# A change to a kernel

A Trainium2 kernel in raw Bass. Each change is traced through the code before it is run; then its result is given, and at the end why.

## The inputs

From the reference program:

~~~python
D_MODEL = 1024
BATCH = 1
SEQ = 512
DEPTH = 1
D_MIX = 2 * D_MODEL
D_ATT = D_MIX // 2
ATT_HEAD_DIM = 64
ATT_HEADS = D_ATT // ATT_HEAD_DIM
ATT_STEPS = 128
DILATIONS = (1, 4, 16)
D_SSM = D_MIX - D_ATT
SSM_HEAD_DIM = 64
SSM_HEADS = D_SSM // SSM_HEAD_DIM
SSM_GROUPS = 2
SSM_STATE = 128
CONV_WIDTH = 4
CHUNK = 128
D_CONV = D_SSM + 2 * SSM_GROUPS * SSM_STATE
D_IN_PROJ = 4 * D_ATT + D_SSM + D_CONV + SSM_HEADS
SPLITS = (D_ATT, 2 * D_ATT, 3 * D_ATT, 4 * D_ATT, 4 * D_ATT + D_SSM, 4 * D_ATT + D_SSM + D_CONV)
NORM_EPS = 1e-5
N_MIXERS = 2
EPS = 1e-6
GDN_QK_HEADS = 8
GDN_V_HEADS = 16
GDN_HEAD_DIM = 128
GDN_CONV = 4
GDN_CHUNK = 64
GDN_QK_W = GDN_QK_HEADS * GDN_HEAD_DIM
GDN_V_W = GDN_V_HEADS * GDN_HEAD_DIM
GDN_CONV_W = 2 * GDN_QK_W + GDN_V_W
GDN_IN = GDN_CONV_W + GDN_V_W + 2 * GDN_V_HEADS
NSA_HEADS = 16
NSA_GROUPS = 4
NSA_HPG = NSA_HEADS // NSA_GROUPS
NSA_HEAD_DIM = 64
NSA_CMP_LEN = 32
NSA_CMP_STRIDE = 16
NSA_SLC_LEN = 64
NSA_TOP_K = 8
def setup_inputs(seed=0):
    out = dict(first_inputs(seed))
    for name, value in second_inputs(seed + 1).items():
        if name != "x":
            out[name + "_2"] = value
    return out
def setup_inputs(seed=0):
    import zlib
    import numpy as np
    out = dict(_drawn_inputs(seed))
    spreads = {}
    factors = {'conv_b': 3.586, 'ada_b_2': 5.19, 'gdn_norm_w_2': 3.151}
    for name, (base, spread) in spreads.items():
        noise = np.random.default_rng([zlib.crc32(name.encode()), seed]).standard_normal(out[name].shape)
        drawn = base * np.exp(spread * noise) if base else spread * noise
        out[name] = jnp.asarray(drawn.astype(out[name].dtype))
    for name, factor in factors.items():
        out[name] = (out[name] * factor).astype(out[name].dtype)
    return out
~~~

## The kernel

This version passes the check below. Parts that the changes do not touch are left out, as marked.

~~~python
from contextlib import ExitStack
import numpy as np
import concourse.bass as bass
from concourse import mybir
F32 = mybir.dt.float32
F32R = mybir.dt.float32r
ALU = mybir.AluOpType
ACT = mybir.ActivationFunctionType
P = 128
SEQ, D_MODEL = 512, 1024
TT = SEQ // P
KT = D_MODEL // P
HALF = KT // 2
COLS = 512
# ... lines 15 to 73 left out
class Own:
# ... lines 75 to 80 left out
    def wait(self, n=None):
        self.eng.wait_ge(self.sem, self.base + (self.n if n is None else n))
def three_products(nc, out, w_hi, w_lo, x_hi, x_lo, first, last):
    nc.tensor.matmul(out, w_hi, x_hi, start=first, stop=False, skip_group_check=True)
    nc.tensor.matmul(out, w_hi, x_lo, start=False, stop=False, skip_group_check=True)
    return nc.tensor.matmul(out, w_lo, x_hi, start=False, stop=last, skip_group_check=True)
def build(nc, a):
    ctx = ExitStack()
    with ctx:
# ... lines 90 to 94 left out
        resid = sb("resid", [P, TT, D_MODEL])
        modc = sb("modc", [P, 3 * KT])
        row_f = sb("row_f", [P, TT])
# ... lines 98 to 182 left out
class WeightStream:
# ... lines 184 to 191 left out
    def load_ahead(sp, ahead, to, w, order=(0, 1)):
        for s in order:
            sp.dma_start(to[s], w[:, HALF * s:HALF * (s + 1), 0:COLS]).then_inc(ahead[s], 16)
# ... lines 195 to 210 left out
    def channels(self, pe, n, par, banks, x_hi, x_lo, banks_free):
        pe.wait_ge(banks_free, n + 1)
        for s in range(2):
            self.wait_unit(pe, s, n)
            for e in range(4):
                for kk in range(HALF):
                    k = HALF * s + kk
                    cols = slice(e * P, (e + 1) * P)
# ... lines 219 to 232 left out
class Halves:
    def __init__(self):
        self.parts = []
    def __getitem__(self, at):
        p, k, cols = at
        return self.parts[k // HALF][p, k % HALF, cols]
class StepSizes:
# ... lines 240 to 254 left out
    def exponentials(self, act):
        act.wait_ge(self.abs_ok, 1)
        self.nc.scalar.activation(self.soft[:, 2], self.soft[:, 1], ACT.Exp, scale=-1.0).then_inc(self.exp_ok, 1)
# ... lines 258 to 285 left out
def projections1(nc, a, ahead, split, raw, masks, small, cond, resid, qk, vals, tok, xbc, dt, adt, bias_in, pool_dmas):
# ... lines 287 to 292 left out
    with ctx:
# ... lines 294 to 306 left out
        ps = ctx.psum("ps1", [P, 8, COLS], F32)
# ... lines 308 to 330 left out
        def _(sp):
# ... lines 332 to 358 left out
            for h, to in enumerate(early_bias(resid)):
                sp.dma_start(to, a["att_bias"][h]).then_inc(bias_in[h], 16)
        @block.scalar
        def _(act):
            def high_x(i):
                ks = slice(KP * i, KP * (i + 1))
# ... lines 365 to 412 left out
            for j in range(B_Z):
# ... lines 414 to 417 left out
                read_out(N_Z + j, (N_Z + j) % 2, tok[:, :, j * COLS:(j + 1) * COLS], ACT.Silu)
# ... lines 419 to 429 left out
        def _(dve):
            nc.vector.memset(zeros, 0.0).then_inc(zeros_ok, 1)
            dve.sem_inc(w.lo_ready, 2)
            def low_x(i):
                ks = slice(KP * i, KP * (i + 1))
# ... lines 435 to 452 left out
            def modulate(m):
# ... lines 454 to 456 left out
                if k:
                    dve.wait_ge(mod_step, m - 1)
                    ins = nc.vector.scalar_tensor_tensor(out=acc, in0=rows, scalar=cond[:, k:k + 1], in1=acc,
                                                         op0=ALU.mult, op1=ALU.add)
# ... lines 461 to 481 left out
        def _(pe):
            pe.sem_inc(w.units_used, 2)
            pe.sem_inc(banks_free, 1)
            def steps_part(s):
                for k in range(HALF * s, HALF * (s + 1)):
                    if k % KP == 0:
                        pe.wait_ge(x_lo_ok, k // KP + 1)
                    mm = three_products(nc, ps[0:SSM_HEADS, 7, :], wdt_hi[:, k, :], wdt_lo[:, k, :], x_hi[:, k, :],
# ... lines 490 to 498 left out
            for part in (x_hi, x_lo):
                for e in range(4):
                    for kk in range(HALF):
                        nc.tensor.matmul(ps[:, e, :], w.hi[0][:, kk, e * P:(e + 1) * P], part[:, kk, :],
                                         start=part is x_hi and kk == 0, stop=False, skip_group_check=True)
            w.wait_unit(pe, 0, 0)
            for e in range(4):
                for kk in range(HALF):
# ... lines 507 to 511 left out
            for e in range(4):
                for kk in range(HALF):
                    k = HALF + kk
                    cols = slice(e * P, (e + 1) * P)
                    mm = three_products(nc, ps[:, e, :], w.hi[1][:, kk, cols], w.lo[1][:, kk, cols],
# ... lines 517 to 533 left out
def attention(nc, a, ahead, mix_in, raw, m_g, resid, masks, qk, vals, tok, bias_in):
    ctx = Phase(nc, "attention")
    with ctx:
        sb, sem = ctx.sb, ctx.sem
        ident = masks[:, IDENT, :]
        bias = early_bias(resid) + [resid[:, 0, SEQ * i:SEQ * (i + 1)] for i in range(2)]
# ... lines 540 to 584 left out
        def _(pe):
            def scores(p):
                for n, (x, qt) in enumerate(ORDER):
# ... lines 588 to 592 left out
                    rows = slice(64 * x, 64 * x + 64)
# ... lines 594 to 631 left out
        def _(dve):
            def add_bias(h, tiles):
# ... lines 634 to 637 left out
                for qt in tiles:
# ... lines 639 to 641 left out
                    nc.vector.tensor_tensor_reduce(
                        probs[:, h % 4, at:at + keys], score_bank(h % 2, qt), bias[h % 4][:, SEQ - keys:SEQ],
                        -QK_SCALE, 3e38, ALU.add, ALU.min, negmax[:, h % 4, qt:qt + 1]).then_inc(biased, 1)
# ... lines 645 to 650 left out
            def finish(h):
                x = h % 2
                dve.wait_ge(valued, h + 1)
                sums = ps_o[:, x, 0:65 * TT].rearrange("p (t c) -> p t c", c=65)
                nc.vector.reciprocal(recip[:, x, :], sums[:, :, HD]).then_inc(recip_ok, 1)
                dve.wait_ge(recip_ok, h + 1)
                for qt in range(TT):
                    y = tok[:, qt, h * HD:(h + 1) * HD]
                    nc.vector.scalar_tensor_tensor(out=y, in0=sums[:, qt, 0:HD], scalar=recip[:, x, qt:qt + 1], in1=y,
# ... lines 660 to 676 left out
        def _(act):
            def exponentials(h, tiles):
                for qt in tiles:
# ... lines 680 to 682 left out
                    nc.scalar.activation(probs[:, h % 4, at:at + keys], probs[:, h % 4, at:at + keys], ACT.Exp,
                                         scale=-1.0, bias=negmax[:, h % 4, qt:qt + 1]).then_inc(exped, 1)
# ... lines 685 to 705 left out
def scan_and_output(nc, a, ahead, wba, wba_in, mix_in, split, raw, att_f, m_g, masks, small, resid, row_f, tok, xbc, dt, adt, modc,
# ... lines 707 to 713 left out
    OUT_UNITS = ((0, 0), (0, 4), (1, 0), (1, 4), (0, 8), (0, 12), (1, 8), (1, 12))
# ... lines 715 to 717 left out
    with ctx:
# ... lines 719 to 721 left out
        m_hi = sb("m_hi", [P, KT, SEQ], F32R)
        m_lo = sb("m_lo", [P, KT, SEQ], F32R)
# ... lines 724 to 734 left out
        row_g = sb("row_g", [P, D_MODEL])
        row_b = sb("row_b", [P, D_MODEL])
        junk = sb("junk", [P, D_MODEL])
# ... lines 738 to 743 left out
        mod_acc = xbc[:].rearrange("p a b -> p (a b)")[:, 0:3 * D_MODEL]
        ps = ctx.psum("ps", [P, 8, COLS], F32)
# ... lines 746 to 757 left out
        acc_made, added = sem("acc_made"), sem("added")
        sum_ok = sem("sum_ok")
# ... lines 760 to 767 left out
        def heads_of(g):
            return slice(g * HPG, (g + 1) * HPG)
# ... lines 770 to 774 left out
        def _(sp):
            def load_unit(u):
                half, k = OUT_UNITS[u]
                sp.wait_ge(w.lo_ready, u - 1)
                sp.dma_start(raw[u % 2][:], w_v[:, k:k + HALF, half * COLS:(half + 1) * COLS]).then_inc(w.landed[u % 2], 16)
            sp.dma_start(resid[:], a["x"].rearrange("(t p) d -> p t d", p=P)).then_inc(rows_in, 16)
            sp.dma_start(row_g[:], a["ln_g"].partition_broadcast(P)).then_inc(rows_in, 16)
            sp.dma_start(row_b[:], a["ln_b"].partition_broadcast(P)).then_inc(rows_in, 16)
# ... lines 783 to 797 left out
        def _(pe):
            pe.sem_inc(w.units_used, 2)
            def turn(e):
                bank = 7 - e % 4 if e < KT else e % 4
                if e % KT >= 4:
                    pe.wait_ge(m_lo_ok, e - 3)
                for t in range(TT):
                    tr = nc.tensor.transpose(ps[:, bank, t * P:(t + 1) * P], tok[:, t, e * P:(e + 1) * P], ident)
# ... lines 806 to 847 left out
            def unit_tile(u, t, bank, first, last, lows=False):
                s, k0 = u % 2, OUT_UNITS[u][1]
                rows = slice(t * P, (t + 1) * P)
                for kk in range(HALF):
# ... lines 852 to 854 left out
                    mm = three_products(nc, ps[:, bank, :], m_hi[:, k, rows], m_lo[:, k, rows],
                                        w.hi[s][:, kk, :], w.lo[s][:, kk, :], first and kk == 0, last and kk == HALF - 1)
                return mm
            def group(i, parts=(0, 1)):
                n, t = divmod(i, TT)
                if i:
                    pe.wait_ge(added, i)
                for x in parts:
                    u = 2 * n + x
                    pe.wait_ge(w.lo_ready, u + 1)
                    if i == 0:
                        pe.wait_ge(m_lo_ok, KT if x else HALF + 1)
# ... lines 867 to 869 left out
                    elif x:
                        mm.then_inc(acc_made, 1)
            flat = adt[:].rearrange("p c h -> p (c h)")
            for n, mask in enumerate((upper, below, ones)):
# ... lines 874 to 893 left out
            for t in range(TT):
                if t == TT - 1:
                    pe.wait_ge(added, GROUPS)
# ... lines 897 to 903 left out
            for t in range(TT):
                mm = unit_tile(5, t, 4 + t, False, True)
                if t < TT - 1:
                    mm.then_inc(acc_made, 1)
# ... lines 908 to 912 left out
            for t in range(TT):
# ... lines 914 to 917 left out
                unit_tile(7, t, t, False, True).then_inc(acc_made, 1)
            pe.wait_ge(mod_in, 16)
            pe.wait_ge(added, GROUPS + 1)
# ... lines 921 to 924 left out
        def _(act):
            def round_unit(u):
                w.round(act, u % 2, u // 2)
            def high(e):
                act.wait_ge(turned, e + 1)
                bank = 7 - e % 4 if e < KT else e % 4
                nc.scalar.activation(m_hi[:, slot_of(e), :], ps[:, bank, :], ACT.Identity, scale=m_g[:, e:e + 1]).then_inc(m_hi_ok, 1)
# ... lines 932 to 946 left out
            def squares(c):
                act.wait_ge(z_ok, G * (c + 1))
                act.wait_ge(sum_ok, TT + c)
                nc.scalar.activation(junk[:], tok[:, c, D_MODEL:], ACT.Square, accum_out=sumsq[:, c:c + 1]).then_inc(sum_ok, 1)
# ... lines 951 to 962 left out
            for t in range(TT):
                if t:
                    act.wait_ge(sum_ok, t)
                nc.scalar.activation(junk[:], tok[:, t, 0:D_MODEL], ACT.Square, accum_out=att_f[:, t:t + 1]).then_inc(sum_ok, 1)
# ... lines 967 to 982 left out
            for t in range(TT):
# ... lines 984 to 988 left out
                act.wait_ge(sum_ok, 2 * TT + t)
                nc.scalar.activation(junk[:], resid[:, t, :], ACT.Square, accum_out=row_f[:, t:t + 1])\
                    .then_inc(sum_ok, 1)
                if t:
                    act.wait_ge(factor_ok, ROW_FACTOR[t - 1])
                    nc.scalar.activation(tok[:, t - 1, 0:D_MODEL], resid[:, t - 1, :], ACT.Copy, scale=row_f[:, t - 1:t])
        @block.gpsimd
        def _(pool):
            nc.gpsimd.memset(half_neg[:], -0.5).then_inc(pool_step, 1)
            steps = 1
            def rsqrt(values, of, scale, eps):
                nonlocal steps
                pool.wait_ge(pool_step, steps)
                nc.gpsimd.tensor_scalar(values, of, scale, eps, ALU.mult, ALU.add).then_inc(pool_step, 1)
# ... lines 1003 to 1020 left out
            for s in range(STEPS):
# ... lines 1022 to 1024 left out
                if s == 1:
                    pool.wait_ge(sum_ok, TT)
                    rsqrt(att_f[:], att_f[:], ALPHA ** 2 / D_MODEL, ALPHA ** 2 * EPS1)
            pool.wait_ge(sum_ok, 2 * TT)
            rsqrt(sumsq[:], sumsq[:], ALPHA ** 2 / D_MODEL, ALPHA ** 2 * EPS1)
# ... lines 1030 to 1032 left out
            def last_factor(t):
                pool.wait_ge(sum_ok, 2 * TT + t + 1)
                rsqrt(row_f[:, t:t + 1], row_f[:, t:t + 1], 1.0 / D_MODEL, EPS2)
# ... lines 1036 to 1041 left out
        def _(dve):
# ... lines 1043 to 1045 left out
            def low(e):
                dve.wait_ge(m_hi_ok, e + 1)
                bank = 7 - e % 4 if e < KT else e % 4
                nc.vector.scalar_tensor_tensor(out=m_lo[:, slot_of(e), :], in0=ps[:, bank, :], scalar=m_g[:, e:e + 1],
                                               in1=m_hi[:, slot_of(e), :], op0=ALU.mult, op1=ALU.subtract).then_inc(m_lo_ok, 1)
# ... lines 1051 to 1073 left out
            def outputs(s):
# ... lines 1075 to 1086 left out
                if c:
                    own.wait(y_step)
                    own.did(nc.vector.tensor_tensor(y[:], ps_yd, y[:], ALU.add))
                    y_step = own.n
                if s < FIRST:
                    dve.wait_ge(st_made, s + 1)
                    if c:
                        own.wait(state_step)
                        nc.vector.tensor_tensor(state[:, g], ps_st, state[:, g], ALU.add).then_inc(st_ok, 1)
# ... lines 1096 to 1100 left out
                own.did(nc.vector.tensor_tensor(y[:], y[:] if c else ps_yd, xs_tok[:, g], ALU.add))
                z = tok[:, c, D_MODEL + g * GW:D_MODEL + (g + 1) * GW].rearrange("p (h e) -> p h e", e=HD)
                own.wait()
                nc.vector.tensor_tensor(z, y[:], z, ALU.mult).then_inc(z_ok, 1)
            def add(half, t, bank, factor):
                x = resid[:, t, half * COLS:(half + 1) * COLS]
                nc.vector.scalar_tensor_tensor(out=x, in0=ps[:, bank, :], scalar=factor[:, t:t + 1], in1=x,
                                               op0=ALU.mult, op1=ALU.add).then_inc(added, 1)
            def add_group(i):
# ... lines 1110 to 1113 left out
                if t < TT - 1:
                    dve.wait_ge(acc_made, (TT - 1) * n + t + 1)
                else:
                    dve.wait_ge(w.units_used, 2 + 2 * (n + 1))
                add(n, t, ACC, att_f)
            def half_stats(half, t):
                own.did(nc.vector.bn_stats(stats[:, t, half, :], resid[:, t, half * COLS:(half + 1) * COLS]))
# ... lines 1121 to 1153 left out
            for t in range(TT):
                if t < TT - 1:
                    dve.wait_ge(acc_made, 2 * (TT - 1) + t + 1)
                else:
                    dve.wait_ge(w.units_used, 8)
                dve.wait_ge(added, t + 1)
                add(0, t, 4 + t, sumsq)
            rest(7)
            for t in range(TT):
                dve.wait_ge(added, GROUPS + t + 1)
                half_stats(0, t)
            def before_factor(t):
                dve.wait_ge(acc_made, 3 * (TT - 1) + t + 1)
                dve.wait_ge(added, TT + t + 1)
                add(1, t, t, sumsq)
                dve.wait_ge(added, GROUPS + TT + t + 1)
# ... lines 1170 to 1174 left out
                own.did(nc.vector.scalar_tensor_tensor(out=resid[:, t, :], in0=resid[:, t, :],
# ... lines 1176 to 1178 left out
            def after_factor(t, step):
                dve.wait_ge(factor_ok, LAYER_FACTOR[t])
                own.wait(step)
                nc.vector.scalar_tensor_tensor(out=resid[:, t, :], in0=resid[:, t, :], scalar=ln_f[:, t:t + 1],
                                               in1=row_b[:], op0=ALU.mult, op1=ALU.add).then_inc(normed, 1)
# ... lines 1184 to 1189 left out
            own.did(nc.vector.tensor_tensor(modc[:], ps[:, 4, 0:3 * KT], mod_b[:], ALU.add))
            own.wait()
            nc.vector.scalar_tensor_tensor(out=gain[:], in0=modc[:, KT:2 * KT], scalar=1.0, in1=g_col[:],
                                           op0=ALU.add, op1=ALU.mult)
def second_mixer(nc, a, ahead, wba, wba_in, split, raw, masks, resid, row_f, modc, gain, small, z):
# ... lines 1195 to 1197 left out
    B_CONV, B_Z, N_BA = D_CONV2 // COLS, D_Z2 // COLS, 2 * V_HEADS
    NB, HB = 2, 4
    ctx = Phase(nc, "mixer2")
    with ctx:
# ... lines 1202 to 1204 left out
        with ExitStack() as last:
            w3 = [last.enter_context(nc.sbuf_tensor(f"mixer2_w3_{n}", [P, HALF, COLS], F32R)) for n in ("hi", "lo")]
# ... lines 1207 to 1235 left out
        half = sb("half", [P, 2, HB * TT])
        sums = sb("sums", [P, 2, 2, TT])
        ms = sb("ms", [P, 2, TT])
        rs = sb("rs", [P, 2, 2, TT])
        pre, acc, soft, rows = spare_buffers(resid)
# ... lines 1241 to 1246 left out
        h_hi.parts.append(sb("ha_hi", [P, HALF, SEQ], F32R))
        h_lo.parts.append(sb("ha_lo", [P, HALF, SEQ], F32R))
        with ExitStack() as early:
            h_hi.parts.append(early.enter_context(nc.sbuf_tensor("mixer2_hb_hi", [P, HALF, SEQ], F32R)))
            h_lo.parts.append(early.enter_context(nc.sbuf_tensor("mixer2_hb_lo", [P, HALF, SEQ], F32R)))
# ... lines 1252 to 1256 left out
        S = sb("S", [P, 2, P])
        junk = sb("junk", [P, 2, P])
        xn = z[:, :, 0:D_MODEL]
# ... lines 1260 to 1262 left out
        C = resid[:].rearrange("p t (m c) -> p (t m) c", c=P)
# ... lines 1264 to 1270 left out
        Cf, Uf = space_t[:, 0], space_t[:, 1]
        steps, E = es[:, 0], es[:, 1]
        O = [flat(es[:, s]).rearrange("p (h c e) -> p h c e", h=2, c=TT) for s in range(2)]
        vr = [vr_all[:, s] for s in range(2)]
        vst = flat(raw[1][:])[:, 0:2 * SEQ].rearrange("p (h t) -> p h t", h=2)
        vr_first = flat(raw[1][:])[:, 2 * SEQ:].rearrange("p (h c e) -> p h c e", h=2, c=TT)
# ... lines 1277 to 1283 stand in the diff
        ps = ctx.psum("ps", [P, 8, COLS])
        Z_BANKS = (0, 1) * 4 + (6, 7, 2, 3, 4, 5, 0, 1)
        Y_BANKS = (1, 0, 6, 7, 2, 3, 1, 0)
        psA, psZ = ps[:, 2:4, :], ps[:, 4:6, :]
        psK, psO, psW = (ps[:, b, :].rearrange("p (n c) -> p n c", c=P) for b in (0, 6, 7))
        x1_out = sem("x1_out")
        xn_ok = sem("xn_ok")
# ... lines 1291 to 1308 left out
        pool_s = sem("pool_s")
# ... lines 1310 to 1345 left out
        wo_hi = sem("wo_hi")
        wo_lo = [sem(f"wo_lo{s}") for s in range(3)]
        yp_half, yp_made, yp_out = sem("yp_half"), sem("yp_made"), sem("yp_out")
        b_used = sem("b_used")
        acc_made = sem("acc_made")
        gate_in, gate_made, gate_out = sem("gate_in"), sem("gate_made"), sem("gate_out")
        part_ok = sem("part_ok")
# ... lines 1353 to 1358 stand in the diff
        OUT_LO = [w.lo[0], w.lo[1], w3[1]]
        block = ctx.enter_context(nc.Block())
        def out_count(v, place):
            return sum(OUT_UNITS[n][place] == OUT_UNITS[v][place] for n in range(v + 1))
        def out_rest(engine, queue, v):
            slot, r = OUT_UNITS[v][:2]
            queue.wait_ge(wo_hi, v + 1)
            engine.tensor_tensor(OUT_LO[slot][:], raw[r][:], OUT_HI[slot][:], ALU.subtract).then_inc(wo_lo[slot], 1)
# ... lines 1367 to 1378 left out
        UP, LOW = slice(0, 64), slice(64, P)
# ... lines 1380 to 1389 left out
        def _(sp):
            def load(n):
                for s in range(2):
                    w.load(sp, s, n, w_in[:, HALF * s:HALF * (s + 1), n * COLS:(n + 1) * COLS])
# ... lines 1394 to 1403 left out
            def load_out(v):
                _, r, k, half = OUT_UNITS[v]
                sp.dma_start(raw[r][:], w_out[:, k:k + HALF, half * COLS:(half + 1) * COLS]).then_inc(wo_in[r], 16)
            sp.dma_start(a["x1"].rearrange("(t p) d -> p t d", p=P), resid[:]).then_inc(x1_out, 16)
# ... lines 1408 to 1482 left out
            sp.wait_ge(ux_ok, 2 * NB * HB)
            sp.dma_start(row_g, a["final_g"].partition_broadcast(P)).then_inc(row_g_in, 16)
            sp.wait_ge(v_made, NB * HB * 4)
            sp.dma_start(resid[:], a["x1"].rearrange("(t p) d -> p t d", p=P)).then_inc(x_in, 16)
            out = a["out"].rearrange("(t p) d -> p t d", p=P)
            for t in range(TT - 1):
                sp.wait_ge(last_ok, t + 1)
                sp.dma_start(out[:, t, :], resid[:, t, :]).then_inc(out_s, 16)
            for n in range(2):
                cols = slice(n * COLS, (n + 1) * COLS)
                sp.wait_ge(last_ok, TT + n)
                sp.dma_start(out[:, TT - 1, cols], resid[:, TT - 1, cols]).then_inc(out_s, 16)
            sp.wait_ge(out_s, 16 * (TT + 1))
        @block.tensor
        def _(pe):
# ... lines 1498 to 1509 left out
            for s in range(2):
                w.wait_unit(pe, s, 0)
                for e in range(4):
                    for kk in range(HALF):
                        k = HALF * s + kk
                        cols = slice(e * P, (e + 1) * P)
# ... lines 1516 to 1519 left out
                        mm = three_products(nc, ps[:, e, :], w.hi[s][:, kk, cols], w.lo[s][:, kk, cols],
                                            h_hi[:, k, :], h_lo[:, k, :], k == 0, k == KT - 1)
                mm.then_inc(w.units_used, 1)
                if s == 0:
                    pe.wait_ge(low_ok, KT)
                    pe.wait_ge(ba_split, 2)
                    for k in range(KT):
                        mm = three_products(nc, ps[0:N_BA, 7, :], wba_hi[:, k, :], wba_lo[:, k, :], h_hi[:, k, :],
# ... lines 1528 to 1538 left out
            for n, mask in enumerate((upper, below, ones)):
                mm = nc.tensor.matmul(psA[:, 0, n * P:n * P + TT * V_HEADS], mask, flat(g[:]), start=True, stop=True)
            mm.then_inc(sums_ok, 1)
            def z_triple(u, half, kk):
                n, t = divmod(u, TT)
                rows_t = slice(t * P, (t + 1) * P)
# ... lines 1545 to 1557 left out
                k = HALF * half + kk
                mm = three_products(nc, ps[:, Z_BANKS[u], :], h_hi[:, k, rows_t], h_lo[:, k, rows_t],
                                    w.hi[half][:, kk, :], w.lo[half][:, kk, :], k == 0, k == KT - 1)
                if kk == HALF - 1:
# ... lines 1562 to 1565 left out
            def z_unit(v, half):
                for kk in range(HALF):
# ... lines 1568 to 1571 left out
            def build(i, j):
                slot = j % 2
                pe.wait_ge(st_in[slot], i * 128 + 32 * (j // 2 + 1))
# ... lines 1575 to 1582 left out
                for x, bank in enumerate((psO, psW)):
                    for c in range(TT):
                        tr = nc.tensor.transpose(bank[:, c, :], st[:, slot, x, c * P:(c + 1) * P], ident)
# ... lines 1586 to 1590 left out
                for c in range(TT):
                    cols = slice(c * P, (c + 1) * P)
                    for x in range(2):
                        mm = nc.tensor.matmul(psA[:, 1 - x, cols], st[:, slot, 1, cols], st[:, slot, x, cols],
# ... lines 1595 to 1617 left out
            def double(i, j, kind, lv, grp):
                bank = psZ if kind == "Z" else psA
# ... lines 1620 to 1636 left out
                for c in range(TT):
                    m = 4 * grp + c
                    out = bank[:, grp, c * P:(c + 1) * P]
# ... lines 1640 to 1650 left out
            def chunk_products(i, j, c, fill):
                slot, cols = j % 2, slice(c * P, (c + 1) * P)
                if c:
                    pe.wait_ge(s_ok, at(i, 5, j, S_COUNT[c]))
                    nc.tensor.matmul(flat(psK[:, 0:2, :]), st[:, slot, 1, cols], flat(S[:]), start=True, stop=True)\
                        .then_inc(ks_made, 1)
                    pe.wait_ge(o_ok, at(i, 4, j, c))
                    nc.tensor.matmul(flat(psO[:, 0:2, :]), st[:, slot, 0, cols], flat(S[:]), start=True, stop=True)\
                        .then_inc(qs_made, 1)
                else:
                    pe.wait_ge(st_in[slot], i * 128 + 32 * (j // 2 + 3))
# ... lines 1662 to 1669 left out
                for h in range(2):
                    rhs = R[:, h, :] if c else values_of(i, j)[:, h, 0, :]
                    mm = nc.tensor.matmul(psW[:, h, :], U[slot][:, 4 * h + c, :], rhs, start=True, stop=True)
# ... lines 1673 to 1688 left out
            def turn_m(e, bank):
                pe.wait_ge(z_ok, 8 * (e // 2 + 1))
                for t in range(TT):
                    tr = nc.tensor.transpose(ps[:, bank, t * P:(t + 1) * P], z[:, t, e * P:(e + 1) * P], ident)
                tr.then_inc(m_turned, 1)
            def y_triple(v, half, kk):
                n, t = divmod(v, TT)
                rows_t = slice(t * P, (t + 1) * P)
                k = HALF * half + kk
# ... lines 1698 to 1713 left out
                mm = three_products(nc, ps[:, Y_BANKS[v], :], m_hi[:, k, rows_t], m_lo[:, k, rows_t],
                                    w.hi[half][:, kk, :], w.lo[half][:, kk, :], k == 0, k == KT - 1)
                if kk == HALF - 1:
# ... lines 1717 to 1719 left out
                        mm.then_inc(yp_half, 1)
            def y_unit(v, half):
                for kk in range(HALF):
                    y_triple(v, half, kk)
            def y_pair(u, half):
                for v in (u, u + 1):
# ... lines 1726 to 1737 stand in the diff
                pe.wait_ge(gate_in, 1)
                nc.tensor.matmul(ps[:, 1, :], ones, diag[:, b * COLS:(b + 1) * COLS], start=True, stop=True)\
                    .then_inc(gate_made, 1)
            FIRST = [(8, 0), (9, 0), (10, 0), (8, 1), (9, 1), (11, 0), (10, 1), (11, 1)] +\
                    [(8 + n % HALF, n // HALF) for n in range(2 * HALF, TT * HALF)]
            def last_fill(n):
# ... lines 1744 to 1750 left out
                if n >= 5:
                    k, t = FIRST[n - 5]
                    pe.wait_ge(m_lo_ok, 9 + max(k - 8, t))
                    out_triple(0, k, t)
# ... lines 1755 to 1770 left out
            for i in range(NB):
# ... lines 1772 to 1822 left out
            for k, t in FIRST[11:]:
                mm = out_triple(0, k, t)
# ... lines 1825 to 1827 left out
            for t in range(TT):
                for k in (12, 13):
                    out_triple(0, k, t)
            for e in (14, 15):
                turn_m(e, 15 - e)
            pe.wait_ge(heads_out, NB)
            pe.wait_ge(wo_lo[0], 4)
            for t in range(TT):
# ... lines 1836 to 1851 stand in the diff
            act.sem_inc(w.hi_ready, 1)
            for e in range(KT):
                act.wait_ge(h_turned, e + 1)
                nc.scalar.activation(h_hi[:, e, :], ps[:, 4 + e % 4, :], ACT.Identity, scale=gain[:, e:e + 1],
                                     bias=modc[:, e:e + 1]).then_inc(high_ok, 1)
            w.round(act, 1, 0)
            act.wait_ge(wba_in, 16)
# ... lines 1859 to 1870 left out
            nc.scalar.activation(beta[:], ba[:, :, 0:V_HEADS], ACT.Exp, scale=-1.0).then_inc(beta_step, 1)
# ... lines 1872 to 1874 left out
            def evacuate_z(u):
                n, t = divmod(u, TT)
                act.wait_ge(zp_made, u + 1)
                nc.scalar.activation(z[:, t, n * COLS:(n + 1) * COLS], ps[:, Z_BANKS[u], :], ACT.Silu).then_inc(zp_out, 1)
# ... lines 1879 to 1903 left out
            def squares(i, j):
# ... lines 1905 to 1907 left out
                for bank, to in ((psO, ssq), (psW, ssk)):
                    for c in range(TT):
                        nc.scalar.activation(bank[:, c, :], bank[:, c, :], ACT.Square, accum_out=to[:, j, c:c + 1])\
# ... lines 1911 to 1917 left out
            def compact(i, j):
                act.wait_ge(c_ok, at(i, 1, j, 1))
                for r in range(4):
                    rows_r = slice(32 * r, 32 * r + 32)
                    nc.scalar.activation(Cc[rows_r, 8 * j:8 * j + 8, :], C[rows_r, 8 * j:8 * j + 8, rows_r], ACT.Copy)\
                        .then_inc(cc_ok, 1)
            def evacuate(i, j, kind, lv, grp):
                q = 2 * lv + grp + 1
                ms4 = slice(4 * grp, 4 * grp + 4)
# ... lines 1927 to 1940 left out
            def out_squares(i, j, c):
# ... lines 1942 to 1944 left out
                for h in range(2):
                    nc.scalar.activation(junk[:, h, :], O[j % 2][:, h, c, :], ACT.Square, scale=P ** -0.5,
                                         accum_out=sums[:, j % 2, h, c:c + 1]).then_inc(osq_ok, 1)
            def high(e, bank):
                act.wait_ge(m_turned, e + 1)
                nc.scalar.activation(m_hi[:, e % 8, :], ps[:, bank, :], ACT.Identity, scale=m_g[:, e:e + 1])\
                    .then_inc(m_hi_ok, 1)
            def round_out(v, done, count):
                slot, r = OUT_UNITS[v][:2]
                act.wait_ge(wo_in[r], 16 * out_count(v, 1))
                act.wait_ge(done, count)
                nc.scalar.activation(OUT_HI[slot][:], raw[r][:], ACT.Copy).then_inc(wo_hi, 1)
            def evacuate_y(u):
                n, t = divmod(u, TT)
                act.wait_ge(yp_made, u + 1)
                nc.scalar.activation(partial[:, t, n * COLS:(n + 1) * COLS], ps[:, Y_BANKS[u], :], ACT.Copy).then_inc(yp_out, 1)
            def gate_out_half(b):
                act.wait_ge(gate_made, b + 1)
                nc.scalar.activation(row_b[:, b * COLS:(b + 1) * COLS], ps[:, 1, :], ACT.Copy).then_inc(gate_out, 1)
            def chunk_part(i, j, c, fill):
                if c:
                    act.wait_ge(qs_made, at(i, 3, j, c))
                    act.wait_ge(o_ok, at(i, 4, j, c))
                    for h in range(2):
                        nc.scalar.activation(qt[:, h, :], psO[:, h, :], ACT.Copy,
                                             scale=dsel[:, 0, 2 * j + h, c:c + 1]).then_inc(qt_ok, 1)
# ... lines 1971 to 2009 left out
            for i in range(NB):
# ... lines 2011 to 2066 left out
                out_squares(i, HB - 1, TT - 1)
            act.wait_ge(heads_out, NB)
            for e in (12, 13):
                high(e, 13 - e)
            round_out(6, b_used, 1)
            round_out(7, o_made, NB * HB * TT)
            for e in (14, 15):
# ... lines 2074 to 2086 stand in the diff
                nc.gpsimd.memset(half[:, n, :], e).then_inc(pool_s, 1)
            pool.wait_ge(pool_s, 2)
            def log_decay_steps(i, j):
                if j:
                    pool.wait_ge(seg_made, at(i, 1, j - 1, 1))
                gs = gsel[:, 2 * j:2 * j + 2, :].rearrange("p h c -> p (h c)")
                nc.gpsimd.tensor_tensor(steps, upper.unsqueeze(1).broadcast_to([P, 8, P]),
                                        gs.unsqueeze(2).broadcast_to([P, 8, P]), ALU.mult).then_inc(steps_ok, 1)
            def expand(i, j, compact, full, done):
                for grp in range(2):
                    if done is tx_ok:
                        pool.wait_ge(v_made, at(i, 4, j - 1, 2 + grp + 1))
                    expand_group(nc.gpsimd, j, grp, compact, full, done)
            def norm_factor(i, j):
                pool.wait_ge(osq_ok, at(i, 8, j, 8))
                nc.gpsimd.tensor_tensor(ms[:], sums[:, j % 2], qe[:, j, :].unsqueeze(1).broadcast_to([P, 2, TT]),
                                        ALU.add).then_inc(pool_s, 1)
                pool.wait_ge(pool_s, at(i, 1, j, 3))
# ... lines 2105 to 2118 left out
            def add_partial(t):
                if t:
                    pool.wait_ge(part_ok, 2 * t)
                nc.gpsimd.tensor_tensor(gated, partial[:, t, :], row_b, ALU.mult).then_inc(part_ok, 1)
                pool.wait_ge(part_ok, 2 * t + 1)
                nc.gpsimd.tensor_tensor(resid[:, t, :], resid[:, t, :], gated, ALU.add).then_inc(part_ok, 1)
# ... lines 2125 to 2134 left out
            for i in range(NB):
# ... lines 2136 to 2160 left out
                else:
# ... lines 2162 to 2164 left out
                    pool.wait_ge(z_ok, 8 * (NB * HB - 1))
                    for t in range(3):
                        add_partial(t)
                gate_heads(i, HB - 1)
                norm_factor(i, HB - 1)
                finish(i, HB - 1)
            add_partial(3)
            out_rest(nc.gpsimd, pool, 7)
            for t in range(TT):
# ... lines 2174 to 2185 stand in the diff
            own = Own(dve, own_s)
            dve.sem_inc(w.lo_ready, 2)
            nc.vector.tensor_scalar(xn[:, TT - 1, :], resid[:, TT - 1, :], row_f[:, TT - 1:TT], None, ALU.mult).then_inc(xn_ok, 1)
            w.rest(nc.vector, dve, 0, 0)
            for e in range(KT):
                dve.wait_ge(high_ok, e + 1)
                nc.vector.scalar_tensor_tensor(out=h[:, e, :], in0=ps[:, 4 + e % 4, :], scalar=gain[:, e:e + 1],
                                               in1=h_hi[:, e, :], op0=ALU.mult, op1=ALU.subtract).then_inc(h_ok, 1)
                dve.wait_ge(h_ok, e + 1)
                nc.vector.tensor_scalar(h_lo[:, e, :], h[:, e, :], modc[:, e:e + 1], None, ALU.add).then_inc(low_ok, 1)
# ... lines 2196 to 2209 left out
            def select(i):
# ... lines 2211 to 2215 left out
                heads = slice(i * (2 * HB), (i + 1) * (2 * HB))
# ... lines 2217 to 2219 left out
            for b in range(B_CONV):
# ... lines 2221 to 2225 left out
                if b == 1:
                    soft_steps.finish(dve).then_inc(g_ok, 1)
                    dve.wait_ge(beta_step, 1)
                    nc.vector.tensor_scalar(beta[:], beta[:], 1.0, None, ALU.add).then_inc(beta_step, 1)
# ... lines 2230 to 2232 left out
            def select_decays(i):
# ... lines 2234 to 2236 left out
                heads = slice(i * (2 * HB), (i + 1) * (2 * HB))
# ... lines 2238 to 2240 left out
            def scale_kq(i, j):
                dve.wait_ge(sq_ok, at(i, 8, j, 8))
                nc.vector.tensor_scalar(kss[:, j, :], ssk[:, j, :], EPS2, None, ALU.add).then_inc(kss_ok, 1)
# ... lines 2244 to 2270 left out
            def factors(i):
                nc.vector.tensor_scalar(qe[:], ssq[:], EPS2, P * EPS2, ALU.add, ALU.mult).then_inc(scales_ok, 1)
# ... lines 2273 to 2277 left out
            def invert_32(i, beside):
# ... lines 2279 to 2283 left out
                for s in range(31):
                    if s in beside:
                        beside[s]()
                    later, rows_s = slice(s + 1, 32), s + 1
# ... lines 2288 to 2293 left out
                    own.did(nc.vector.tensor_tensor(ud[:, later, 0:rows_s], ud[:, later, 0:rows_s], t, ALU.add))
# ... lines 2295 to 2316 left out
            def chunk_part(i, j, c, fill):
                slot = j % 2
# ... lines 2319 to 2336 left out
                if c < TT - 1:
# ... lines 2338 to 2340 left out
                    if c:
                        dve.wait_ge(s_ok, at(i, 5, j, S_COUNT[c]))
                        for h in range(2):
                            nc.vector.scalar_tensor_tensor(out=S[:, h, :], in0=S[:, h, :],
                                                           scalar=dsel[:, 2, 2 * j + h, c:c + 1], in1=psK[:, 2 + h, :],
                                                           op0=ALU.mult, op1=ALU.add).then_inc(s_ok, 1)
# ... lines 2347 to 2350 left out
                out = O[slot][:, :, c, :]
                if c == 0 and j >= 2:
                    dve.wait_ge(z_gated, at(i, 1, j - 2, 1))
                if c:
                    dve.wait_ge(qt_ok, at(i, 6, j, 2 * c))
                    nc.vector.tensor_tensor(out, psO[:, 2:4, :], qt[:], ALU.add).then_inc(o_ok, 1)
# ... lines 2357 to 2359 left out
            def low(e, bank):
                dve.wait_ge(m_hi_ok, e + 1)
                nc.vector.scalar_tensor_tensor(out=m_lo[:, e % 8, :], in0=ps[:, bank, :], scalar=m_g[:, e:e + 1],
                                               in1=m_hi[:, e % 8, :], op0=ALU.mult, op1=ALU.subtract).then_inc(m_lo_ok, 1)
# ... lines 2364 to 2406 left out
            for i in range(NB):
# ... lines 2408 to 2411 left out
            def finish_row(t, halves=1):
# ... lines 2413 to 2415 left out
                for n in range(halves):
                    cols = slice(n * D_MODEL // halves, (n + 1) * D_MODEL // halves)
                    nc.vector.scalar_tensor_tensor(out=resid[:, t, cols], in0=resid[:, t, cols], scalar=row_f[:, t:t + 1],
                                                   in1=row_g[:, cols], op0=ALU.mult, op1=ALU.mult).then_inc(last_ok, 1)
            def add_gated(x, y, gate, n):
                own.did(nc.vector.tensor_tensor(scratch[1][:, 0:n], y, gate, ALU.mult))
                own.wait()
# ... lines 2423 to 2429 stand in the diff
                    if half_n == 0:
                        dve.wait_ge(part_ok, 2 * (t + 1))
                    add_gated(resid[:, t, cols], ps[:, (2, 3, 4, 5, 6, 7, 0, 1)[TT * half_n + t], :], row_b[:, cols], COLS)\
# ... lines 2433 to 2438 stand in the diff
    import numpy as _np
    import concourse.bacc as _bacc
    from concourse.bass_utils import run_bass_kernel_spmd as _run
    nc = _bacc.Bacc("TRN2", target_bir_lowering=False, num_devices=1)
    f = {k: _np.ascontiguousarray(v) for k, v in inputs.items()}
    def by_channel(v):
        return _np.ascontiguousarray(v.reshape(-1, P).T)
# ... lines 2446 to 2472 left out
    a["x1"] = nc.dram_tensor("x1_kept", (SEQ, D_MODEL), F32, kind="Internal").ap()
    a["mod"] = nc.dram_tensor("mod_kept", (P, 2, MOD_COLS), F32, kind="Internal").ap()
    a["qkv"] = nc.dram_tensor("qkv_kept", (D_CONV2 // P, P, SEQ), F32, kind="Internal").ap()
    a["out"] = nc.dram_tensor("out_0", (1, SEQ, D_MODEL), F32, kind="ExternalOutput").ap()[0]
# ... lines 2477 to 2479 left out
~~~

## The check

Each version is built for the chip and then run in the instruction-level simulator with its race detector on. The run must end, and the outputs must be finite and agree with the reference within bounds. A version can fail by a data race, a semaphore race, a deadlock, NaN or inf, wrong values, a read of memory that it has not written, or a refusal by the build. The simulator fills memory that was never written with NaN and refuses most reads of bytes that still belong to an earlier tile.

## Change 1, to the kernel above

~~~diff
--- before.py
+++ after.py
@@ -1277,7 +1277,7 @@
         m_hi, m_lo = h_hi, h_lo
         partial = z[:, :, 0:D_MODEL]
         gated = flat(es[:, 0])
-        halves = sums[:, :, 0, :]
+        halves, last_sum = sums[:, :, 0, :], sums[:, 0, 1, TT - 1:TT]
         row_g, row_b = flat(Uc[:]), flat(Tc[:])
         diag = space_t[:, 0, 0:D_MODEL]
         scratch = [flat(ktok[:].rearrange("p j c e -> p (j c) e"))[:, D_MODEL * n:D_MODEL * (n + 1)] for n in range(2)]
@@ -1353,6 +1353,7 @@
         added, sum_ok, factor_ok, last_ok = sem("added"), sem("sum_ok"), sem("factor_ok"), sem("last_ok")
         out_s = sem("out_s")
         S_COUNT = (0, 1, 3, 5)
+        QUARTERS = (slice(0, COLS // 2), slice(COLS // 2, COLS))
         OUT_UNITS = ((0, 0, 0, 0), (1, 0, 4, 0), (0, 0, 0, 1), (1, 1, 4, 1),
                      (0, 0, 8, 0), (1, 0, 12, 0), (0, 0, 8, 1), (2, 1, 12, 1))
         OUT_HI = [w.hi[0], w.hi[1], w3[0]]
@@ -1726,12 +1727,12 @@
                     y_unit(v, half)
             def out_bank(half, t):
                 return (2, 3, 4, 5, 6, 7, 0, 1)[TT * half + t]
-            def out_triple(half, k, t):
+            def out_triple(half, k, t, cols=slice(0, COLS), bank=None):
                 v = 4 + 2 * half + (k - 8) // HALF
                 slot = OUT_UNITS[v][0]
                 rows_t = slice(t * P, (t + 1) * P)
-                return three_products(nc, ps[:, out_bank(half, t), :], m_hi[:, k - 8, rows_t], m_lo[:, k - 8, rows_t],
-                                      OUT_HI[slot][:, k % HALF, :], OUT_LO[slot][:, k % HALF, :], k == 8, k == 15)
+                return three_products(nc, ps[:, out_bank(half, t) if bank is None else bank, cols],
+                                      m_hi[:, k - 8, rows_t], m_lo[:, k - 8, rows_t], OUT_HI[slot][:, k % HALF, cols], OUT_LO[slot][:, k % HALF, cols], k == 8, k == 15)
             def gate_row(b):
                 if b:
                     pe.wait_ge(gate_out, b)
@@ -1836,16 +1837,23 @@
                 if t == 2:
                     pe.wait_ge(m_lo_ok, 16)
                 for k in range(8, 12):
-                    out_triple(1, k, t)
+                    out_triple(1, k, t, QUARTERS[0] if t == TT - 1 else slice(0, COLS))
             for t in range(TT):
                 for k in (14, 15):
                     mm = out_triple(0, k, t)
                 mm.then_inc(acc_made, 1)
             pe.wait_ge(wo_lo[2], 1)
-            for t in range(TT):
+            for t in range(TT - 1):
                 for k in range(12, 16):
                     mm = out_triple(1, k, t)
                 mm.then_inc(acc_made, 1)
+            for k in range(12, 16):
+                mm = out_triple(1, k, TT - 1, QUARTERS[0])
+            mm.then_inc(acc_made, 1)
+            pe.wait_ge(added, 1)
+            for k in range(8, 16):
+                mm = out_triple(1, k, TT - 1, QUARTERS[1], 2)
+            mm.then_inc(acc_made, 1)
         @block.scalar
         def _(act):
             act.dma_start(masks2[:], a["masks2"]).then_inc(consts_in, 16)
@@ -2074,13 +2082,19 @@
                 high(e, 15 - e)
             for half_n in range(2):
                 cols = slice(half_n * COLS, (half_n + 1) * COLS)
-                for t in range(TT):
+                for t in range(TT - half_n):
                     n = TT * half_n + t
                     act.wait_ge(added, n + 1)
                     if n:
                         act.wait_ge(sum_ok, n)
                     nc.scalar.activation(scratch[0][:, cols], resid[:, t, cols], ACT.Square, scale=D_MODEL ** -0.5,
                                          accum_out=halves[:, half_n, t:t + 1]).then_inc(sum_ok, 1)
+            for n, quarter in enumerate(QUARTERS):
+                cols = slice(COLS + quarter.start, COLS + quarter.stop)
+                act.wait_ge(added, 2 * TT + n)
+                act.wait_ge(sum_ok, 2 * TT - 1 + n)
+                nc.scalar.activation(scratch[0][:, cols], resid[:, TT - 1, cols], ACT.Square, scale=D_MODEL ** -0.5,
+                                     accum_out=(halves[:, 1, TT - 1:TT], last_sum)[n]).then_inc(sum_ok, 1)
         @block.gpsimd
         def _(pool):
             for n, e in enumerate((0.5, -0.5)):
@@ -2174,12 +2188,17 @@
                 pool.wait_ge(sum_ok, t + 1)
                 nc.gpsimd.tensor_scalar(halves[:, 0, t:t + 1], halves[:, 0, t:t + 1], 1.0, EPS2, ALU.mult, ALU.add)\
                     .then_inc(pool_s, 1)
+            pool.wait_ge(pool_s, 2 + NB * HB + TT)
             for t in range(TT):
                 pool.wait_ge(sum_ok, TT + t + 1)
-                pool.wait_ge(pool_s, 2 + NB * HB + TT)
-                nc.gpsimd.tensor_tensor(row_f[:, t:t + 1], halves[:, 0, t:t + 1], halves[:, 1, t:t + 1], ALU.add)\
-                    .then_inc(pool_s, 1)
-                pool.wait_ge(pool_s, 2 + NB * HB + TT + t + 1)
+                if t == TT - 1:
+                    nc.gpsimd.tensor_tensor(halves[:, 0, t:t + 1], halves[:, 0, t:t + 1], halves[:, 1, t:t + 1], ALU.add)\
+                        .then_inc(pool_s, 1)
+                    pool.wait_ge(pool_s, 2 + NB * HB + TT + t + 1)
+                    pool.wait_ge(sum_ok, 2 * TT + 1)
+                other = last_sum if t == TT - 1 else halves[:, 1, t:t + 1]
+                nc.gpsimd.tensor_tensor(row_f[:, t:t + 1], halves[:, 0, t:t + 1], other, ALU.add).then_inc(pool_s, 1)
+                pool.wait_ge(pool_s, 2 + NB * HB + TT + t + 1 + t // (TT - 1))
                 nc.gpsimd.tensor_tensor(row_f[:, t:t + 1], row_f[:, t:t + 1], half[:, 1, 0:1], ALU.pow).then_inc(factor_ok, 1)
         @block.vector
         def _(dve):
@@ -2423,7 +2442,7 @@
                 return nc.vector.tensor_tensor(x, x, scratch[1][:, 0:n], ALU.add)
             for half_n in range(2):
                 cols = slice(half_n * COLS, (half_n + 1) * COLS)
-                for t in range(TT):
+                for t in range(TT - half_n):
                     dve.wait_ge(acc_made, TT * half_n + t + 1)
                     if half_n or t:
                         dve.wait_ge(added, TT * half_n + t)
@@ -2433,6 +2452,11 @@
                         .then_inc(added, 1)
                     if half_n and t in (1, 2):
                         finish_row(t - 1)
+            for n, quarter in enumerate(QUARTERS):
+                cols = slice(COLS + quarter.start, COLS + quarter.stop)
+                dve.wait_ge(acc_made, 2 * TT + n)
+                dve.wait_ge(added, 2 * TT - 1 + n)
+                add_gated(resid[:, TT - 1, cols], ps[:, 1 + n, quarter], row_b[:, cols], COLS // 2).then_inc(added, 1)
             finish_row(2)
             finish_row(3, 2)
 def kernel(**inputs):
~~~

### Trace

1. The diff, in order.
 - Names: `last_sum = sums[:, 0, 1, TT - 1:TT]` is a new view beside `halves`.
 - `QUARTERS` is (0:256, 256:512).
 - `out_triple` gains `cols` and `bank`.
 - PE: the last tile (half 1, t=3) is split. Quarter 0 stays in bank 1. Quarter 1 goes to bank 2 after `pe.wait_ge(added, 1)`, and `acc_made` gains one increment.
 - ACT: the half-1 loop stops at t=2, then two quarter squares use `added` and `sum_ok`.
 - Pool: one more add for t=3, and the `pool_s` counts move.
 - DVE: the half-1 loop stops at t=2, then two quarter adds read banks 1 and 2.

2. PE shapes and banks. For half 1, `(2, 3, 4, 5, 6, 7, 0, 1)[TT * half + t]` gives 6, 7, 0, 1. In the early k=8..11 loop, t=0..2 use all 512 columns and t=3 uses columns 0:256 of bank 1. Later `out_triple(1, k, TT - 1, QUARTERS[0])` continues k=12..15 in bank 1, columns 0:256. The output is 256 columns wide and the moving operand `OUT_HI[slot][:, k % HALF, cols]` is also 256 wide, so the shapes agree. Other callers pass no `cols` and get 0:512, bank None, as before.

3. Accumulation flags. Is a group's start able to wipe another open group? The Trainium skill's PSUM page says the first-matmul flag clears the bits of the whole 2 KiB bank on the quadrants written. Bank 1 holds only quarter 0 after its k=8 start. Between k=11 and k=12 PE runs half 0, k=14,15 in banks 2..5, then half 1, t=0..2 in banks 6, 7, 0. None is bank 1. Quarter 1 runs k=8..15 without a break in bank 2, and its start at k=8 clears bits of a finished group. Neither group loses its sum.

4. Bank 1 before its start: `turn_m(14, 1)` wrote it, and ACT `high` and DVE `low` read it. `pe.wait_ge(m_lo_ok, 16)` at t==2 precedes t=3 and covers the low parts, each of which waited on `m_hi_ok`. That closes bank 1.

5. Bank 2 reuse. Its earlier content is half 0, t=0, which DVE reads through `add_gated(resid[:, t, cols], ps[:, 2, :], ...)`. Does `added >= 1` prove the read finished? The PSUM read is the multiply under `own.did`. Then `own.wait()` precedes the add whose completion increments `added`. So value 1 follows completion of the read. DVE's next reads are banks 3, 4, 5, 6, 7, 0, 1, so no engine touches bank 2 while quarter 1 is being written.

6. Can the new PE wait hang? Added 1 needs `acc_made` 1, issued earlier by PE in the k=14,15 loop, and `part_ok` 2, from Pool's `add_partial(0)`, which is issued before its last head. Neither depends on PE work after the wait. The wait is met.

7. Weights for quarter 1. k=8..11 gives v=6, slot 0; k=12..15 gives v=7, slot 2. `wo_lo[0]` >= 4 and `wo_lo[2]` >= 1 stand above on PE. `OUT_UNITS` has no later unit in slot 0 or 2, so slot 0 still holds unit 6. `m_hi`/`m_lo` slices for k-8 = 0..7 are complete at `m_lo_ok` 16.

8. `acc_made` on PE: half 0 gives 1..4, half 1 t=0..2 gives 5..7, quarter 0 gives 8, quarter 1 gives 9. DVE waits: 1..4, then 5, 6, 7, then `2 * TT + n` = 8, 9. All match, from one producer.

9. `added` on DVE: 1..4, 5..7, then quarters 8 and 9. Quarter n waits 7+n, so `scratch[1][:, 0:256]` is overwritten only after the previous add that read it has completed. PSUM operands: n=0 reads bank 1, columns 0:256; n=1 reads bank 2, columns 256:512, exactly where PE wrote. `resid` and `row_b` columns are 512:768 and 768:1024, matching weight columns of half 1. Each multiply has one PSUM input, which the hardware allows.

10. Was a gate wait lost with t=3? The waits visible in the loop are `acc_made`, `added` and, for half 0, `part_ok` 2, 4, 6, 8. The quarters come after those in DVE order. Nothing in `row_b` is rewritten in the printed tail.

11. ACT: half 0 t=0..3 and half 1 t=0..2 produce `sum_ok` 1..7. Quarter 0 waits `added` 8 and `sum_ok` 7, giving 8; quarter 1 waits 9 and 8, giving 9. `scratch[0]` columns 512:768 and 768:1024 were last written by half 1 t=2, completed at 7. The two `accum_out` targets are both [P,1].

12. `last_sum` aliasing. `halves` is `sums[:, :, 0, :]`; `last_sum` is index [0, 1, 3], disjoint. Its earlier users are ACT `out_squares` with j even, h=1, c=3, and Pool `norm_factor` reading `sums[:, 0]` for j even. Pool waits for the squares by `osq_ok` and for its own read by `pool_s`, and only afterwards issues `add_partial(3)`. DVE needs `part_ok` 8 for `added` 4, and ACT writes `last_sum` at `added` 9. Ordered. First new read: Pool after `sum_ok` 9, so it is written.

13. Pool counts. The prior constant is 2 memsets + 8 heads + 4 = 14, confirmed by `at(i, 1, j, 3)` for one step per head. The wait on 14 is now before the loop. t=0: add makes 15, wait 15. t=1: 16, 16. t=2: 17, with `2 // 3` = 0, wait 17. t=3: the in-place add makes 18 and the wait is 14+3+1 = 18. After `sum_ok` 9, the add into `row_f` makes 19, and the wait is 18 + `3 // 3` = 19. Then pow. Should the in-place read be unsafe? The EPS write to `halves[:, 0, 3]` finished at 14, and `halves[:, 1, 3]` at `sum_ok` 8.

14. Value: row 3 sum = half 0 + EPS2 + quarter 0 + quarter 1, every column once. Scale 1.0 and EPS2 are applied once.

15. Row finishing. Rows 0 and 1 still finish at t=1,2; `factor_ok` 2 needs `sum_ok` 6, from `added` 6, already issued. `finish_row(2)` needs `sum_ok` 7. `finish_row(3, 2)` writes `resid` row 3; the lines with its wait are left out, but they are untouched, and `factor_ok` 4 follows `sum_ok` 9, after ACT's last read. `last_ok` still reaches 5 in total, as SP expects.

16. Weighing: no fault found. The riskiest new access is PE's write of bank 2 columns 256:512; `pe.wait_ge(added, 1)`, with DVE's `own.wait()` before that increment, closes it. The second risk, Pool's shifted counts, comes out at 18 and 19 exactly. The forecast is that the version ends with matching values.

Verdict before the run: it passes the check (chance of passing: 93 in 100).

### Result

The version passed the check. It also gave the right result on a Trainium2 chip.

## Why change 1 passed

A near version failed with a data race:

~~~text
PsumBankConflict: PSUM bank conflict (core 0): DVE READ(mixer2_ps) and the earlier PE WRITE(mixer2_ps) both use PSUM bank 1, partitions 0-31, and nothing orders them: the earlier instruction is PE instruction #4682 and engine DVE is only synchronized with PE instructions through #4670.
Prior Instruction I-7488 :  PE Matmult out=[dt.float32@mixer2_ps_set+768:[[4096, 128], [1, 256]]] in=[dt.float32r@mixer2_w3_hi_set+1792:[[2048, 128], [1, 256]], dt.float32r@mixer2_hb_lo_set+1920:[[2048, 128], [1, 128]]] start_tensor_calc=False stop_tensor_calc=True tile_size=(128, 128) tile_position=(0, 0)  update:S[mixer2_acc_made]++1
[cut]
~~~

From that version to this one:

~~~diff
--- before.py
+++ after.py
@@ -1728,10 +1728,10 @@
             def out_bank(half, t):
                 return (2, 3, 4, 5, 6, 7, 0, 1)[TT * half + t]
-            def out_triple(half, k, t, cols=slice(0, COLS)):
+            def out_triple(half, k, t, cols=slice(0, COLS), bank=None):
                 v = 4 + 2 * half + (k - 8) // HALF
                 slot = OUT_UNITS[v][0]
                 rows_t = slice(t * P, (t + 1) * P)
-                return three_products(nc, ps[:, out_bank(half, t), cols], m_hi[:, k - 8, rows_t], m_lo[:, k - 8, rows_t],
-                                      OUT_HI[slot][:, k % HALF, cols], OUT_LO[slot][:, k % HALF, cols], k == 8, k == 15)
+                return three_products(nc, ps[:, out_bank(half, t) if bank is None else bank, cols],
+                                      m_hi[:, k - 8, rows_t], m_lo[:, k - 8, rows_t], OUT_HI[slot][:, k % HALF, cols], OUT_LO[slot][:, k % HALF, cols], k == 8, k == 15)
             def gate_row(b):
                 if b:
@@ -1838,5 +1838,5 @@
                     pe.wait_ge(m_lo_ok, 16)
                 for k in range(8, 12):
-                    out_triple(1, k, t)
+                    out_triple(1, k, t, QUARTERS[0] if t == TT - 1 else slice(0, COLS))
             for t in range(TT):
                 for k in (14, 15):
@@ -1848,8 +1848,11 @@
                     mm = out_triple(1, k, t)
                 mm.then_inc(acc_made, 1)
-            for cols in QUARTERS:
-                for k in range(12, 16):
-                    mm = out_triple(1, k, TT - 1, cols)
-                mm.then_inc(acc_made, 1)
+            for k in range(12, 16):
+                mm = out_triple(1, k, TT - 1, QUARTERS[0])
+            mm.then_inc(acc_made, 1)
+            pe.wait_ge(added, 1)
+            for k in range(8, 16):
+                mm = out_triple(1, k, TT - 1, QUARTERS[1], 2)
+            mm.then_inc(acc_made, 1)
         @block.scalar
         def _(act):
@@ -2454,5 +2457,5 @@
                 dve.wait_ge(acc_made, 2 * TT + n)
                 dve.wait_ge(added, 2 * TT - 1 + n)
-                add_gated(resid[:, TT - 1, cols], ps[:, 1, quarter], row_b[:, cols], COLS // 2).then_inc(added, 1)
+                add_gated(resid[:, TT - 1, cols], ps[:, 1 + n, quarter], row_b[:, cols], COLS // 2).then_inc(added, 1)
             finish_row(2)
             finish_row(3, 2)
~~~

The place most likely to break is the overlap between DVE reading the first quarter and PE still computing the second. The deciding rule, on the skill's PSUM page and enforced by the message, is that two engines may not use one bank and quadrant unordered, even at disjoint columns.

The near version kept both quarters in bank 1. Its first quarter's `mm.then_inc(acc_made, 1)` released DVE while PE went on with `out_triple(1, k, TT - 1, cols)`. The named write is at 768 = 512 + 256, so it is bank 1, second quarter. DVE was synchronized only through #4670. The 12 instructions from there to #4682 are four `k` times three products.

Here the second quarter runs whole, `for k in range(8, 16)`, into bank 2, and DVE reads `ps[:, 1 + n, quarter]`. Bank 1 has received its last PE write when `acc_made` reaches 8. The early `k` 8..11 pass puts only `QUARTERS[0]` in bank 1.

Bank 2 held half 0, tile 0. `pe.wait_ge(added, 1)` keeps PE out until DVE's multiply has read it, since `own.wait()` stands before the add that increments `added`. DVE returns to bank 2 only at `acc_made` 9. A version without that wait was not run.

The trace in hindsight. The forecast was right. Step 5 decided it, with steps 2 and 8: the second quarter sits in bank 2, the wait on `added` follows DVE's read of the old contents, and DVE returns to the bank only at `acc_made` 9. Recounted: `acc_made` ends at 9, `added` at 9, `sum_ok` at 9, Pool's counts are 14, then 18 and 19, and `last_ok` is 5. Step 15 rested on the left-out waits of `finish_row`, step 13 on the left-out Pool lines for one step per head. The simulator pass settles both for this schedule, and the chip run gave the right values.

To carry over. When an accumulated PSUM tile is split so that a reader starts on one part early, check that the part still being written is in another bank (or quadrant), and that a reused bank's last reader is waited for before the first matmul.
